# A change to a kernel

A Trainium2 kernel in Tile. Each change is traced through the code before it is run; then its result is given, and at the end why.

## The inputs

From the reference program:

~~~python
D_MODEL = 1024
BATCH = 1
SEQ = 2048
DEPTH = 1
DEC_BATCH = 8
DEC_SEQ = 4
PAST_LEN = 8192
PAGE_SIZE = 128
ATTN_WIDTH = D_MODEL // 2
SSM_WIDTH = D_MODEL - ATTN_WIDTH
HEAD_DIM = 64
N_HEADS = ATTN_WIDTH // HEAD_DIM
N_KV_HEADS = 2
GQA_GROUP = N_HEADS // N_KV_HEADS
KV_WIDTH = N_KV_HEADS * HEAD_DIM
WINDOW = 128
BLOCK = WINDOW
GROUP_CH = 16
N_GROUPS = SSM_WIDTH // GROUP_CH
STATE = 64
IN_WIDTH = ATTN_WIDTH + 2 * KV_WIDTH + SSM_WIDTH
D_FF = 2688
CONV_W = 3
EPS = 1e-5
DT_MIN = 1e-3
DT_MAX = 1e-1
MASK_VALUE = -1e30
kernel_name = "hymba_swa_s5_convffn_step"
_first_inputs = setup_inputs
_narrow_inputs = setup_inputs
~~~

The reference program's inputs, by name, type and shape:

~~~text
x_prompt: float32 [1, 2048, 1024]
x_sample: float32 [8, 4, 1024]
cache_k_win: float32 [1, 8, 128, 2, 64]
cache_v_win: float32 [1, 8, 128, 2, 64]
state_ssm_re: float32 [1, 8, 32, 64]
state_ssm_im: float32 [1, 8, 32, 64]
state_conv: float32 [1, 8, 2, 5376]
norm_mix: float32 [1, 1024]
w_in: float32 [1, 1024, 1280]
sinks: float32 [1, 8]
lam_re: float32 [1, 32, 64]
lam_im: float32 [1, 32, 64]
log_step: float32 [1, 32]
b_re: float32 [1, 32, 64, 16]
b_im: float32 [1, 32, 64, 16]
c_re: float32 [1, 32, 16, 64]
c_im: float32 [1, 32, 16, 64]
d_skip: float32 [1, 512]
w_glu: float32 [1, 512, 512]
b_glu: float32 [1, 512]
g_attn: float32 [1, 512]
g_ssm: float32 [1, 512]
w_out: float32 [1, 1024, 1024]
norm_ffn: float32 [1, 1024]
w_up: float32 [1, 1024, 5376]
conv_w: float32 [1, 3, 5376]
conv_b: float32 [1, 5376]
w_down: float32 [1, 2688, 1024]
norm_final: float32 [1024]
~~~

## The kernel

This version passes the check below. Parts that the changes do not touch are left out, as marked.

~~~python
import math
from contextlib import ExitStack, nullcontext
import numpy as np
import concourse.bass as bass
import concourse.tile as tile
from concourse import mybir
F32 = mybir.dt.float32
F32R = mybir.dt.float32r
BF16 = mybir.dt.bfloat16
AF = mybir.ActivationFunctionType
ALU = mybir.AluOpType
AX = mybir.AxisListType
PSUM = bass.MemoryType.PSUM
DRAM = bass.MemoryType.DRAM
P = 128
D = 1024
SEQ = 2048
DB = 8
DS = 4
NSMP = DB * DS
TOK = SEQ + NSMP
KD = D // P
DFF = 2688
NF = DFF // P
NG = 32
NPAIR = NG // 2
NC = SEQ // 8
CU = NC + 2 * DB
CY = NC + DB
EPS = 1e-5
MASK = -1e30
KS = NC + NSMP
MAGIC = 1.5 * 2.0**23
TILES = [(0, 288)] + [(288 + 256 * i, 256) for i in range(7)]
TILES3 = [(260 * i, 260) for i in range(8)]
CB = 10
TILESD = [[(0, 512), (512, 512)], [(1024, 448), (1472, 352), (1824, 256)]]
DLATE, ULATE = 3, 2
YB = 1
FINLOW = -35
HP = 0
MIDDLE = 5
XP = 0
ORDER = """
# ... lines 45 to 52 left out
WOAT = 9
GELQ = lambda nc: (nc.sync, nc.scalar)[GELQI]
GELQI = 0
BDVE = 13
PTACT = ((1, 1), (1, 1))
HPD = 90
UPRE = 0
WOE = ((1, 1), (1, 1), (1, 1), (1, 1), (1, 1))
GLULO = (1, 0, 0, 0)
GB = (6, 3)
WGF = (0, 1)
def _split_const(value, bits):
    m, e = math.frexp(value)
    hi = math.ldexp(round(m * 2**bits) / 2**bits, e)
    return hi, value - hi
class Ctx:
    pass
def split(nc, hi, lo, src, hi_eng, lo_eng):
    i = nc.scalar.copy(hi, src) if hi_eng is nc.scalar else hi_eng.tensor_copy(hi, src)
    return i.ins, lo_eng.tensor_tensor(lo, src, hi.bitcast(F32), ALU.subtract).ins
def mm3(nc, ps, w, x, first, last):
    nc.tensor.matmul(ps, w[0], x[0], start=first, stop=False)
    nc.tensor.matmul(ps, w[0], x[1], start=False, stop=False)
    nc.tensor.matmul(ps, w[1], x[0], start=False, stop=last)
def rstd(c, pool, ps_pool, pstag, ss, n, ones, nm):
    nc = c.nc
    ps = ps_pool.tile([P, 512], F32, tag=pstag, name=f"st_{nm}")
    nc.tensor.matmul(ps[:, :n], ones, ss, start=True, stop=True)
    ln = pool.tile([P, n], F32, tag="ln", name=f"ln_{nm}")
    nc.scalar.activation(ln, ps[:, :n], AF.Ln, bias=c.eps)
    r0 = pool.tile([P, n], F32, tag="r0", name=f"r0_{nm}")
    c.last_exp = nc.scalar.activation(r0, ln, AF.Exp, scale=-0.5).ins
    t = pool.tile([P, n], F32, tag="rt", name=f"t_{nm}")
    nc.vector.scalar_tensor_tensor(t, ps[:, :n], EPS, r0, ALU.add, ALU.mult)
    nc.vector.scalar_tensor_tensor(t, t, -0.5, r0, ALU.mult, ALU.mult)
    r = pool.tile([P, n], F32, tag="rs", name=f"rs_{nm}", bufs=2)
    nc.vector.scalar_tensor_tensor(r, t, 1.5, r0, ALU.add, ALU.mult)
    return r
def rstd_psum(c, pool, ps, ss, n, ones, nm, out=None):
    nc = c.nc
    ps = ps[:, :n]
    nc.tensor.matmul(ps, ones, ss, start=True, stop=True)
    r0 = pool.tile([P, n], F32, tag="r0", name=f"r0_{nm}")
    nc.scalar.activation(r0, ps, AF.Ln, bias=c.eps)
    nc.scalar.activation(r0, r0, AF.Exp, scale=-0.5)
    r = ps if out is None else out
    nc.vector.scalar_tensor_tensor(r, ps, EPS, r0, ALU.add, ALU.mult)
    nc.vector.scalar_tensor_tensor(r, r, -0.5, r0, ALU.mult, ALU.mult)
    nc.vector.scalar_tensor_tensor(r, r, 1.5, r0, ALU.add, ALU.mult)
    return r
def sumsq(c, pool, xs, n, nm, eng=None):
    nc = c.nc
    ss = pool.tile([P, n], F32, tag="ss", name=f"ss_{nm}", bufs=2)
    nc.scalar.activation(ss, xs[0], AF.Square)
    for k, x in enumerate(xs[1:]):
        sq = pool.tile([P, n], F32, tag="sq", name=f"sq_{nm}_{k}", bufs=3)
        nc.scalar.activation(sq, x, AF.Square)
        (eng or nc.vector).tensor_tensor(ss, ss, sq, ALU.add)
    return ss
def sumsq_psum(c, pool, ps, xs, n, nm):
    nc = c.nc
    ps = ps[:, :n]
    nc.scalar.activation(ps, xs[0], AF.Square)
    for k, x in enumerate(xs[1:]):
        sq = pool.tile([P, n], F32, tag="sq", name=f"sq_{nm}_{k}", bufs=3)
        nc.scalar.activation(sq, x, AF.Square)
        nc.vector.tensor_tensor(ps, ps, sq, ALU.add)
    ss = pool.tile([P, n], F32, tag="ss", name=f"ss_{nm}", bufs=2)
    nc.scalar.copy(ss, ps)
    return ss
def load_split_w(c, pool, raw_pool, src, nk, cols, nm, lo_eng=None, hi_eng=None):
    nc = c.nc
    v = src.rearrange("(k p) n -> p k n", p=P)
    out = {}
    for m in cols:
        hi = pool.tile([P, nk, P], F32R, tag=f"{nm}h{m}", name=f"{nm}h{m}")
        lo = pool.tile([P, nk, P], F32R, tag=f"{nm}l{m}", name=f"{nm}l{m}")
        raw = raw_pool.tile([P, KD, P], F32, tag="wur", name=f"{nm}raw{m}")[:, 0:nk]
        nc.sync.dma_start(raw, v[:, :, m * P : m * P + P])
        split(nc, hi, lo, raw, hi_eng or nc.scalar, lo_eng or nc.gpsimd)
        out[m] = (hi, lo)
    return out
def fexp(c, pool, x, n, nm):
    nc, v = c.nc, c.nc.vector
    k = pool.tile([P, n], F32, tag="fe_k", name=f"k_{nm}")
    v.tensor_scalar(k, x, 1.0 / math.log(2.0), MAGIC, ALU.mult, ALU.add)
    v.tensor_scalar(k, k, -MAGIC, None, ALU.add)
    p2 = pool.tile([P, n], BF16, tag="fe_p", name=f"p2_{nm}")
    nc.scalar.activation(p2, k, AF.Exp, scale=math.log(2.0))
    hi, lo = _split_const(math.log(2.0), 12)
    f = pool.tile([P, n], F32, tag="fe_f", name=f"f_{nm}")
    v.scalar_tensor_tensor(f, k, -hi, x, ALU.mult, ALU.add)
    v.scalar_tensor_tensor(f, k, -lo, f, ALU.mult, ALU.add)
    q = pool.tile([P, n], F32, tag="fe_q", name=f"q_{nm}")
# ... lines 147 to 149 left out
    out = pool.tile([P, n], F32, tag=f"fe_o{nm}", name=f"o_{nm}")
    v.scalar_tensor_tensor(out, q, 1.0, p2, ALU.add, ALU.mult)
    return out
def cmul(c, pool, dr, di, ar, ai, br, bi, shape, nm, eng=None):
    v = eng or c.nc.gpsimd
    t1 = pool.tile([P] + shape, F32, tag="cm1", name=f"c1_{nm}")
    t2 = pool.tile([P] + shape, F32, tag="cm2", name=f"c2_{nm}")
    t3 = pool.tile([P] + shape, F32, tag="cm3", name=f"c3_{nm}")
    t4 = pool.tile([P] + shape, F32, tag="cm4", name=f"c4_{nm}")
    v.tensor_tensor(t1, ar, br, ALU.mult)
    v.tensor_tensor(t2, ai, bi, ALU.mult)
    v.tensor_tensor(t3, ar, bi, ALU.mult)
    v.tensor_tensor(t4, ai, br, ALU.mult)
    v.tensor_tensor(dr, t1, t2, ALU.subtract)
    v.tensor_tensor(di, t3, t4, ALU.add)
def renorm(c, pool, r, i, shape, nm):
    v = c.nc.gpsimd
    t1 = pool.tile([P] + shape, F32, tag="cm1", name=f"n1_{nm}")
    t2 = pool.tile([P] + shape, F32, tag="cm2", name=f"n2_{nm}")
    v.tensor_tensor(t1, r, r, ALU.mult)
    v.tensor_tensor(t2, i, i, ALU.mult)
    v.tensor_tensor(t1, t1, t2, ALU.add)
    v.tensor_scalar(t1, t1, -0.5, 1.5, ALU.mult, ALU.add)
    v.tensor_tensor(r, r, t1, ALU.mult)
    v.tensor_tensor(i, i, t1, ALU.mult)
# ... lines 175 to 188 left out
def sincos(c, pool, th, n):
    v = c.nc.vector
    names = ("k", "x", "z", "s", "co", "m", "am", "cq", "t")
    k, x, z, s, co, m, am, cq, t = (pool.tile([P, n], F32, tag=f"sc_{i}", name=f"sc_{i}") for i in names)
# ... lines 193 to 216 left out
    cs = pool.tile([P, n], F32, tag="cs", name="cs")
    sn = pool.tile([P, n], F32, tag="sn", name="sn")
# ... lines 219 to 225 left out
def s5_params(c, keep, pool):
    nc, v, a = c.nc, c.nc.vector, c.a
    N = NG + NPAIR
    prm = pool.tile([P, 3, N], F32, tag="prm", name="prm")
# ... lines 230 to 232 left out
    av = pool.tile([P, N], F32, tag="av", name="av")
    v.tensor_tensor(av, lre, dt, ALU.mult)
    th = pool.tile([P, N], F32, tag="th", name="th")
# ... lines 236 to 241 left out
    pr = keep.tile([P, N, 9], F32, tag="pr", name="pr")
    pi = keep.tile([P, N, 9], F32, tag="pi", name="pi")
# ... lines 244 to 254 left out
    prv = [keep.tile([P, NG, 8], F32, tag=f"prv{i}", name=f"prv{i}") for i in range(2)]
# ... lines 256 to 260 left out
    f = [pool.tile([P, NG], F32, tag=f"ff{i}", name=f"ff{i}") for i in range(6)]
# ... lines 262 to 276 left out
    nsfr = pool.tile([P, NG], F32, tag="nsfr", name="nsfr")
    nsfi = pool.tile([P, NG], F32, tag="nsfi", name="nsfi")
    v.tensor_scalar(nsfr, fr, c.sgn, -1.0, ALU.mult, ALU.mult)
    v.tensor_scalar(nsfi, fi, c.sgn, -1.0, ALU.mult, ALU.mult)
    b1, b2 = (pool.tile([P, NG, 16], F32, tag=f"b{i}", name=f"b{i}") for i in range(2))
    sc1, kc2 = (keep.tile([P, NG, 16], F32, tag=f"sc{i}", name=f"sc{i}") for i in range(2))
# ... lines 283 to 286 left out
    bb1 = keep.tile([P, NG, 16], F32, tag="bb1", name="bb1")
    bb2 = keep.tile([P, NG, 16], F32, tag="bb2", name="bb2")
    t = pool.tile([P, NG, 16], F32, tag="bbt", name="bbt")
# ... lines 290 to 298 left out
    c.dsk = keep.tile([P, NG], F32, tag="dsk", name="dsk")
# ... lines 300 to 302 left out
    r8 = keep.tile([P, NPAIR], F32, tag="r8", name="r8")
# ... lines 304 to 307 left out
    def squared(wr, wi, nm):
        orr = pool.tile([P, NPAIR], F32, tag=f"w{nm}r", name=f"w{nm}r")
        oi = pool.tile([P, NPAIR], F32, tag=f"w{nm}i", name=f"w{nm}i")
        cmul(c, pool, orr, oi, wr, wi, wr, wi, [NPAIR], f"w{nm}")
        renorm(c, pool, orr, oi, [NPAIR], f"w{nm}")
        return orr, oi
# ... lines 314 to 316 left out
    c.fine = [keep.tile([P, NPAIR, 16], F32, tag=f"fine{i}", name=f"fine{i}") for i in range(2)]
    c.coarse = [keep.tile([P, NPAIR, 16], F32, tag=f"coarse{i}", name=f"coarse{i}") for i in range(2)]
# ... lines 319 to 323 left out
    h0 = pool.tile([P, 2, NPAIR, DB], F32, tag="h0p", name="h0p")
    nc.sync.dma_start(h0, a["h0pair"])
    c.h4 = [keep.tile([P, NPAIR, DB], F32, tag=f"h4{i}", name=f"h4{i}") for i in range(2)]
# ... lines 327 to 329 left out
    c.h0s = keep.tile([P, NG, DB], F32, tag="h0s", name="h0s")
    nc.sync.dma_start(c.h0s, a["h0st"])
    c.fin = [keep.tile([P, NPAIR, 1 + DB], F32, tag=f"fin{i}", name=f"fin{i}") for i in range(2)]
def s5_pair(c, pool, ps, gp, uscr, yscr):
    nc, v, gq = c.nc, c.nc.vector, c.nc.gpsimd
    gs = slice(2 * gp, 2 * gp + 2)
    nm = f"s{gp}"
    u = pool.tile([P, 2, CU], F32, tag="u", name=f"u_{nm}", bufs=2)
    nc.sync.dma_start(u, uscr[gs].rearrange("g p c -> p g c"))
    cl = pool.tile([P, 2, 9, 16], F32, tag="cl", name=f"cl_{nm}", bufs=2)
    ct = pool.tile([P, 2, 9, 16], F32, tag="ct", name=f"ct_{nm}")
    vv = pool.tile([P, 2, 8, 16], F32, tag="vv", name=f"vv_{nm}")
# ... lines 342 to 350 left out
    pk = ps.tile([P, 512], F32, tag="w", name=f"pk_{nm}")
# ... lines 352 to 356 left out
    wk = pool.tile([P, 4, P], F32, tag="wk", name=f"wk_{nm}")
# ... lines 358 to 362 left out
    tp = pool.tile([P, 2, P], F32, tag="tp", name=f"tp_{nm}", bufs=2)
# ... lines 364 to 368 left out
    er = pool.tile([P, 16, 16], F32, tag="er", name=f"er_{nm}")
    ei = pool.tile([P, 16, 16], F32, tag="ei", name=f"ei_{nm}")
# ... lines 371 to 373 left out
    t1 = pool.tile([P, 16, 16], F32, tag="a1", name=f"et1_{nm}")
    t2 = pool.tile([P, 16, 16], F32, tag="a2", name=f"et2_{nm}")
# ... lines 376 to 383 left out
    pre = ps.tile([P, 512], F32, tag="w", name=f"pre_{nm}")
    pim = ps.tile([P, 512], F32, tag="w", name=f"pim_{nm}")
    for i, pt in enumerate((pre, pim)):
        for g in range(2):
            nc.tensor.matmul(pt[64 * g : 64 * g + 64, 0:CU], wk[:, g, 64 * i : 64 * i + 64], u[:, g, :],
                             start=True, stop=True)
    a1 = pool.tile([P, NC], F32, tag="a1", name=f"a1_{nm}")
    a2 = pool.tile([P, NC], F32, tag="a2", name=f"a2_{nm}")
    a3 = pool.tile([P, NC], F32, tag="a3", name=f"a3_{nm}")
    a4 = pool.tile([P, NC], F32, tag="a4", name=f"a4_{nm}")
# ... lines 394 to 398 left out
    v.tensor_tensor(a3, a3, a4, ALU.subtract)
    for i, pt in enumerate((pre, pim)):
        v.tensor_tensor(c.fin[i][:, gp, 1 : 1 + DB], c.h4[i][:, gp, :], pt[:, CY:CU], ALU.add)
    x = pool.tile([P, 2, NC], F32, tag="x", name=f"x_{nm}")
# ... lines 403 to 415 left out
    xr = pool.tile([P, 2, CY], F32, tag="xr", name=f"xr_{nm}", bufs=2)
# ... lines 417 to 422 left out
    ysb = pool.tile([P, 2, CY], F32, tag="ysb", name=f"ysb_{nm}", bufs=YB)
    for g in range(2):
        py = ps.tile([P, 512], F32, tag="w", name=f"py_{nm}_{g}")
        nc.tensor.matmul(py[:, 0:CY], tp[:, g, :], u[:, g, 0:CY], start=True, stop=False)
        nc.tensor.matmul(py[:, 0:CY], cl[:, g, 1:9].rearrange("p t h -> p (t h)"), xr[:, g, :],
                         start=False, stop=True)
        nc.scalar.copy(ysb[:, g], py[:, 0:CY])
    nc.sync.dma_start(yscr[gs].rearrange("g p c -> p g c"), ysb)
    yield 1.9
def softmax(c, pool, s, m, nh, sink, tag):
    nc, v = c.nc, c.nc.vector
    ngm = pool.tile([P, nh], F32, tag="ngm", name=f"ngm_{tag}")
    v.tensor_scalar(ngm, m, -1.0, None, ALU.mult)
    den = pool.tile([P, nh], F32, tag="den", name=f"den_{tag}")
    for h in range(nh):
        nc.scalar.activation(s[:, h], s[:, h], AF.Exp, bias=ngm[:, h : h + 1], accum_out=den[:, h : h + 1])
    es = pool.tile([P, nh], F32, tag="es", name=f"es_{tag}")
    v.tensor_tensor(es, sink, ngm, ALU.add)
    nc.scalar.activation(es, es, AF.Exp)
    v.tensor_tensor(den, den, es, ALU.add)
    v.reciprocal(den, den)
    for h in range(nh):
        nc.gpsimd.tensor_scalar(s[:, h], s[:, h], den[:, h : h + 1], 1.0, ALU.mult, ALU.mult)
def attention_block(c, pool, ps, b, qhl, kpad, vprev, vcur, ascr):
    nc, v = c.nc, c.nc.vector
    kb = qb = (b % 2) * P
    ss, pts = [], {}
    for kv in range(2):
        nm = f"b{b}_{kv}"
        s = pool.tile([P, 4, 256], F32, tag="s", name=f"s_{nm}", bufs=4)
        m = pool.tile([P, 4], F32, tag="m", name=f"m_{nm}", bufs=3)
        if b == 0:
            v.memset(s[:, :, 0:P], MASK)
        for hh in range(2):
            pt = ps.tile([P, 512], F32, tag="sc", name=f"sc_{nm}_{hh}")
            for h2 in range(2):
                j = 2 * hh + h2
                q = [qhl[i][:, j, qb : qb + P] for i in range(2)]
                k = [kpad[i][:, kv, kb : kb + 256] for i in range(2)]
                mm3(nc, pt[:, 256 * h2 : 256 * h2 + 256], q, k, True, True)
            for h2 in range(2):
                j = 2 * hh + h2
                lo = P if b == 0 else 0
                with c.tc.high_priority(offset=HP):
                    v.tensor_tensor_reduce(s[:, j, lo:256], pt[:, 256 * h2 + lo : 256 * h2 + 256],
                                           c.bias[:, 4 * kv + j, lo:256], 1.0, c.sink[:, 4 * kv + j : 4 * kv + j + 1],
                                           ALU.add, ALU.max, m[:, j : j + 1])
        softmax(c, pool, s, m, 4, c.sink[:, 4 * kv : 4 * kv + 4], nm)
        ss.append(s)
        yield 1.4
    for kv in range(2):
        nm = f"b{b}_{kv}"
        for ch in range(2):
            tp = ps.tile([P, 512], F32, tag="w", name=f"tp_{nm}_{ch}")
            for j in range(4):
                nc.tensor.transpose(tp[:, P * j : P * j + P], ss[kv][:, j, P * ch : P * ch + P], c.ident)
            pT = pool.tile([P, 512], F32, tag="pT", name=f"pT_{nm}_{ch}", bufs=4)
            if PTACT[kv][ch] and b < BDVE:
                nc.scalar.copy(pT, tp)
            else:
                v.tensor_copy(pT, tp)
            pts[kv, ch] = pT
        yield 0.9
    o_ps = ps.tile([P, 512], F32, tag="w", name=f"o_{b}")
    for ch, vt in ((0, vprev), (1, vcur)):
        for kv in range(2):
            nc.tensor.matmul(o_ps[64 * kv : 64 * kv + 64, :], vt[:, 64 * kv : 64 * kv + 64], pts[kv, ch],
                             start=(ch == 0), stop=(ch == 1))
    o = pool.tile([P, 4, P], F32, tag="o", name=f"osb_{b}", bufs=1)
    nc.scalar.copy(o, o_ps.rearrange("p (j q) -> p j q", j=4))
    nc.sync.dma_start(ascr[:, 0:4, NSMP + b * P : NSMP + b * P + P], o)
    yield 1.9
def sample_loads(c, pool, kf):
    nc, v, a = c.nc, c.nc.vector, c.a
    kc = pool.tile([P, 4, KS], F32, tag="kc", name="kc")
    nc.sync.dma_start(kc[:, :, 0:256], a["kcache"])
    v.tensor_copy(kc[:, :, 256:KS], kf.unsqueeze(1).broadcast_to((P, 4, NSMP)))
    vc = pool.tile([P, DB, P], F32, tag="vc", name="vc")
    nc.sync.dma_start(vc, a["cache_v"])
    bias = pool.tile([P, 2, KS], F32, tag="sbias", name="sbias")
    nc.sync.dma_start(bias, a["bias_s"])
    sink = pool.tile([P, 2], F32, tag="ssink", name="ssink")
    nc.sync.dma_start(sink, a["sink_s"])
    return kc, vc, bias, sink
def sample_attention(c, pool, ps, qs, vf, loads, ascr):
    nc, v = c.nc, c.nc.vector
    kc, vc, bias, sink = loads
    vtp = ps.tile([P, 512], F32, tag="w", name="vtp_s")
    nc.tensor.transpose(vtp[0:NSMP, 0:P], vf, c.ident)
    vn = pool.tile([NSMP, P], F32, tag="vn", name="vn")
    v.tensor_copy(vn, vtp[0:NSMP, 0:P])
    s = pool.tile([P, 2, KS], F32, tag="ssc", name="ssc")
    m = pool.tile([P, 2], F32, tag="sm", name="sm")
    for kv in range(2):
        pt = ps.tile([P, 512], F32, tag="sc", name=f"ssc_{kv}")
        r = slice(64 * kv, 64 * kv + 64)
        for pr in range(4):
            nc.tensor.matmul(pt[32 * pr : 32 * pr + 32, 0:KS], qs[r, pr].rearrange("p j t -> p (j t)"), kc[r, pr, :],
                             start=True, stop=True, tile_position=(64 * kv, 32 * pr))
        v.tensor_tensor_reduce(s[:, kv, :], pt[:, 0:KS], bias[:, kv, :], 1.0, sink[:, kv : kv + 1],
                               ALU.add, ALU.max, m[:, kv : kv + 1])
    softmax(c, pool, s, m, 2, sink, "smp")
    yield 2.2
    pts = []
    for kv in range(2):
        tp = ps.tile([P, 512], F32, tag="w", name=f"tps_{kv}")
        for ch in range(2):
            nc.tensor.transpose(tp[:, P * ch : P * ch + P], s[:, kv, P * ch : P * ch + P], c.ident)
        nc.tensor.transpose(tp[0:NSMP, 256:384], s[:, kv, 256:KS], c.ident)
        pT = pool.tile([P, 2, P], F32, tag=f"spT{kv}", name=f"spT_{kv}")
        v.tensor_copy(pT, tp[:, 0:256].rearrange("p (c q) -> p c q", c=2))
        pN = pool.tile([NSMP, P], F32, tag=f"spN{kv}", name=f"spN_{kv}")
        v.tensor_copy(pN, tp[0:NSMP, 256:384])
        pts.append((pT, pN))
    yield 0.8
    o_ps = ps.tile([P, 512], F32, tag="w", name="o_s")
    for kv in range(2):
        pT, pN = pts[kv]
        r = slice(64 * kv, 64 * kv + 64)
        nc.tensor.matmul(o_ps[r, 0:P], vn[:, r], pN, start=True, stop=False)
        for pr in range(4):
# ... lines 544 to 546 left out
    o = pool.tile([P, 4, 4, 8], F32, tag="so", name="so")
# ... lines 548 to 550 left out
def scaled_hi(c, pool, xtiles, g, n, nm):
    out = []
    for k, x in enumerate(xtiles):
        hi = pool.tile([P, n], F32R, tag="hhi", name=f"hh_{nm}_{k}", bufs=16)
        c.nc.scalar.activation(hi, x, AF.Copy, scale=g[:, k : k + 1])
        out.append(hi)
    return out
def lo_tiles(pool, n, nm):
    t = [pool.tile([P, 2, n], F32R, tag="hlo", name=f"hl_{nm}_{k}", bufs=8) for k in range(0, KD, 2)]
    return t, [t[k // 2][:, k % 2, :] for k in range(KD)]
def body(tc, a):
# ... lines 562 to 564 left out
    def pool(name, side, bufs=1):
        p = tc.tile_pool(name=name, bufs=bufs, side=side, reuse_waits="tile")
        return p.__enter__(), lambda: p.__exit__(None, None, None)
    def psum(name, bufs, side="left"):
        p = tc.tile_pool(name=name, bufs=bufs, space=PSUM, side=side)
        return p.__enter__(), lambda: p.__exit__(None, None, None)
    def after_preload():
        return tc.issue_after(tc.keep_in_program_order(nc.scalar.preload_act_table_set("natural_log_exp_and_others")).ins)
    with ExitStack() as top:
        top.enter_context(tc.manual_schedule(engines={mybir.EngineType.PE}))
        dram = top.enter_context(tc.tile_pool(name="scr", bufs=1, space=DRAM))
        uscr = dram.tile([NG, P, CU], F32, tag="uscr", name="uscr")
        yscr = dram.tile([NG, P, CY], F32, tag="yscr", name="yscr")
        gscr = dram.tile([P, 4, TOK], F32, tag="gscr", name="gscr")
        mscr = dram.tile([P, KD, TOK], F32, tag="mscr", name="mscr")
        x2scr = dram.tile([P, KD, TOK], F32, tag="x2scr", name="x2scr")
        h2scr = dram.tile([P, KD, TOK], F32, tag="h2scr", name="h2scr")
        actscr = dram.tile([P, NF, 2, TOK], F32, tag="actscr", name="actscr")
        t2scr = dram.tile([P, 2, 4, 262], F32, tag="t2scr", name="t2scr")
        qscr = dram.tile([P, 2, 2, 4, 2, 262], F32, tag="qscr", name="qscr")
        loscr = dram.tile([P, KD, TOK], F32, tag="loscr", name="loscr")
        rscr = dram.tile([1, TOK], F32, tag="rscr", name="rscr")
        cst = top.enter_context(tc.tile_pool(name="cst", bufs=1, side="left"))
        vec = cst.tile([P, 3 * KD + 12], F32, tag="vec", name="vec")
# ... lines 589 to 592 left out
        hb_glu = cst.tile([P, 4], F32, tag="hb", name="hb")
        nc.gpsimd.tensor_scalar(hb_glu, b_glu, 0.5, 1.0, ALU.mult, ALU.mult)
        ones = {}
        for dim in (1024, 512):
            ones[dim] = cst.tile([P, P], F32, tag=f"ones{dim}", name=f"ones{dim}")
            nc.vector.memset(ones[dim], 1.0 / dim)
        c.eps = cst.tile([P, 1], F32, tag="eps", name="eps")
# ... lines 600 to 610 left out
        ps, ps_close = psum("p1ps", 6)
        pst, pst_close = psum("p1st", 2)
        def load_x(t0, n, nm):
            xs = []
            for k in range(0, KD, 2):
                x = xh.tile([P, 2, n], F32, tag="x", name=f"x{nm}_{k}", bufs=4)
                nc.sync.dma_start(x, xTv[:, k : k + 2, t0 : t0 + n])
                xs += [x[:, 0, :], x[:, 1, :]]
            return xs
        uperm = [p1u.tile([P, 8, CU], F32, tag=f"up{m}", name=f"up{m}") for m in (3, 2, 1, 0)][::-1]
# ... lines 621 to 635 left out
        def prep2(it):
            t0, n = TILES[it]
            xs = load_x(t0, n, f"2_{it}")
            tiles, lo = lo_tiles(xh, n, f"p2_{it}")
            for k, t in enumerate(tiles):
                nc.sync.dma_start(t.bitcast(F32), loscr[:, 2 * k : 2 * k + 2, t0 : t0 + n])
            return list(zip(scaled_hi(c, xh, xs, g_mix, n, f"p2_{it}"), lo))
        nxt = prep1(0)
        c.ident = cst.tile([P, P], F32, tag="ident", name="ident")
        nc.sync.dma_start(c.ident, a["ident"])
        c.sgn = cst.tile([P, 1], F32, tag="sgn", name="sgn")
        nc.sync.dma_start(c.sgn, a["sgn"])
        c.dmask = keep.tile([16, 16], F32, tag="dmask", name="dmask")
# ... lines 649 to 652 left out
        for it, (t0, n) in enumerate(TILES):
# ... lines 654 to 658 left out
            for m in range(4):
                pt = ps.tile([P, 512], F32, tag="pj", name=f"u_{it}_{m}")
                for k in range(KD):
                    mm3(nc, pt[:, :n], [w[:, k, :] for w in wu[m]], hl[k], k == 0, k == KD - 1)
                pts.append(pt)
                if m == 1:
                    r = rstd(c, p1, pst, "st", ss, n, ones[1024], f"p1_{it}")
                    if it:
                        nc.sync.dma_start(rscr[:, rlast[0] : rlast[0] + rlast[1]], rlast[2][0:1, :])
                    rlast = (t0, n, r)
            ns = NSMP if it == 0 else 0
            c0 = (t0 + ns - NSMP) // 8
            for m, pt in enumerate(pts):
                nc.vector.tensor_tensor(uperm[m][:, :, c0 : c0 + 32].rearrange("p s c -> p c s"),
                                        pt[:, ns:n].rearrange("p (c s) -> p c s", s=8),
# ... lines 674 to 684 left out
        for _ in params:
# ... lines 686 to 702 left out
        att, att_close = pool("att", "left", 2)
# ... lines 704 to 707 left out
        def q_tiles(it):
            return [att.tile([P, 4, 256], F32R, tag=f"q{i}", name=f"q{i}_{it}") for i in range(2)]
        qfirst = q_tiles(0)
        class PS:
            @staticmethod
            def tile(shape, dt, tag, name):
                return (psa if tag == "sc" else psw).tile(shape, dt, tag=tag, name=name)
        class Raw:
            @staticmethod
            def tile(shape, dt, tag, name):
                return att.tile(shape, dt, tag="s", name=name, bufs=4)
        c.bias = kvp.tile([P, 8, 256], BF16, tag="bias", name="bias")
        for i in range(2):
            bias = Raw.tile([P, 4, 256], F32, "s", f"braw{i}")
            nc.sync.dma_start(bias, a["bias"][:, 4 * i : 4 * i + 4])
            nc.vector.tensor_copy(c.bias[:, 4 * i : 4 * i + 4], bias)
        c.sink = kvp.tile([P, 8], F32, tag="sink", name="sink")
        nc.sync.dma_start(c.sink, a["sink"])
        kpads = []
        for i in range(2):
            kp = [kvp.tile([P, 2, 384], F32R, tag=f"kp{i}{j}", name=f"kp{i}{j}") for j in range(2)]
            for t in kp:
                f = t.bitcast(F32)
                nc.gpsimd.memset(f[64:128, 0, :], 0.0)
                nc.gpsimd.memset(f[0:64, 1, :], 0.0)
                if i == 0:
                    nc.gpsimd.memset(f[0:64, 0, 0:P], 0.0)
                    nc.gpsimd.memset(f[64:128, 1, 0:P], 0.0)
            kpads.append(kp)
        vzero = kvp.tile([P, P], F32, tag="vtok", name="vtok_z", bufs=5)
        nc.gpsimd.memset(vzero, 0.0)
        st = Ctx()
        st.vprev = vzero
        st.nxt, st.later = nxt, later
        st.wo, st.gel, st.y, st.samples = {}, {}, {}, True
        def qkv_tile(it):
            t0, n = TILES[it]
            ns = n - 256
            hl = st.nxt
            r = xh.tile([P, n], F32, tag="r", name=f"r2_{it}", bufs=1)
            nc.sync.dma_start(r, rscr[:, t0 : t0 + n].broadcast_to((P, n)))
            if it + 1 < len(TILES):
                st.nxt = st.later or prep2(it + 1)
                st.later = None
            qhl = q_tiles(it) if it else qfirst
            if ns:
                st.qs = kvp.tile([P, 4, 4, 8], F32, tag="qs", name="qs")
                st.ks = kvp.tile([P, NSMP], F32, tag="ks", name="ks")
                st.vs = kvp.tile([P, NSMP], F32, tag="vs", name="vs")
            kp, kq = kpads[it % 2], kpads[(it + 1) % 2]
            vts = []
            st.out = (qhl, kp, vts)
            def transpose_v(f):
                for b in range(2):
                    tp = PS.tile([P, 512], F32, tag="w", name=f"vt_{it}_{b}")
                    nc.tensor.transpose(tp[:, 0:P], f[:, b * P : b * P + P], c.ident)
                    vt = kvp.tile([P, P], F32, tag="vtok", name=f"vtok_{it}_{b}", bufs=5)
                    nc.scalar.copy(vt, tp[:, 0:P])
                    vts.append(vt)
            vf = None
            for m in (5, 4, 0, 1, 2, 3):
                pt = psj.tile([P, 512], F32, tag="pj", name=f"qkv_{it}_{m}")
                for k in range(KD):
                    mm3(nc, pt[:, :n], [w[:, k, :] for w in wq[m]], hl[k], k == 0, k == KD - 1)
                if m == 0:
                    transpose_v(vf)
                f = kvp.tile([P, 256], F32, tag="qkvf", name=f"f_{it}_{m}", bufs=2)
                if m < 4:
                    nc.vector.scalar_tensor_tensor(f, pt[:, ns:n], 0.125, r[:, ns:n], ALU.mult, ALU.mult)
                    split(nc, qhl[0][:, m, :], qhl[1][:, m, :], f, nc.scalar, nc.gpsimd)
                    if ns:
                        nc.vector.scalar_tensor_tensor(st.qs[:, :, m, :], pt[:, 0:ns].rearrange("p (r t) -> p r t", r=4),
# ... lines 780 to 790 left out
                if m == 4:
                    for kv in range(2):
                        rr = slice(64 * kv, 64 * kv + 64)
                        split(nc, kp[0][rr, kv, P:384], kp[1][rr, kv, P:384], f[rr, :], nc.scalar, nc.vector)
                        if it > 0:
                            for i in range(2):
                                nc.gpsimd.tensor_copy(kp[i][rr, kv, 0:P], kq[i][rr, kv, 256:384])
                else:
                    vf = f
                yield 2.65
        def attention_tile(it, out):
            qhl, kp, vts = out
            gens = []
            for b in range(2):
                gens.append(attention_block(c, att, PS, 2 * it + b, qhl, kp, st.vprev, vts[b], mscr))
                st.vprev = vts[b]
            return gens
        def load_wo(m, p, hi_eng, lo_eng):
            tags = ("wuh", "wul") if p is st.wp else (f"woh{m}", f"wol{m}")
            w = [p.tile([P, KD, P], F32R, tag=t, name=f"wo{i}{m}", bufs=3 if p is st.wp else 1) for i, t in enumerate(tags)]
            r = st.wp.tile([P, KD, P], F32, tag="wur", name=f"wor{m}")
            nc.sync.dma_start(r, a["w_out"].rearrange("(k p) n -> p k n", p=P)[:, :, m * P : m * P + P])
            split(nc, *w, r, hi_eng, lo_eng)
            st.wo[m] = w
        def load_y(m, eng):
            st.y[m] = st.yp.tile([P, 8, CY], F32, tag="y", name=f"y_{m}", bufs=2)
            for g in range(8):
                eng.dma_start(st.y[m][16 * g : 16 * g + 16], yscr[8 * m + g].rearrange("(t h) c -> h t c", h=16))
        def gelu(m):
            y = st.y[m]
            for i in range(4):
                o = 0 if i else NSMP
                gt = st.yp.tile([P, 512 + NSMP], F32, tag="gt", name=f"gt_{m}_{i}", bufs=4)
                nc.scalar.activation(gt[:, o : o + 512].rearrange("p (c t) -> p c t", t=8),
                                     y[:, :, 64 * i : 64 * i + 64].rearrange("p t c -> p c t"), AF.Gelu_apprx_tanh)
                if o:
                    nc.scalar.activation(gt[:, 0:o].rearrange("p (b t) -> p b t", t=4),
                                         y[:, 0:4, NC:CY].rearrange("p t b -> p b t"), AF.Gelu_apprx_tanh)
                t0 = NSMP + 512 * i - o
                GELQ(nc).dma_start(gscr[:, m, t0 : t0 + 512 + o], gt[:, 0 : 512 + o])
        def load_gel(it):
            t0, n = TILES3[it]
            gt = st.gl2.tile([P, 4, n], F32, tag="gel", name=f"gel_{it}", bufs=GB[1])
            nc.sync.dma_start(gt, gscr[:, :, t0 : t0 + n])
            return gt
# ... lines 836 to 856 left out
        def merged_sums(it, p3):
            t0, n = TILES3[it]
            mt = []
            for k in range(0, KD, 4):
                t = p3.tile([P, 4, n], F32, tag="mt", name=f"mt_{it}_{k}", bufs=2)
                nc.sync.dma_start(t, mscr[:, k : k + 4, t0 : t0 + n])
                mt += [t[:, i, :] for i in range(4)]
            return mt, [sumsq(c, p3, mt[4 * h : 4 * h + 4], n, f"m{h}_{it}", nc.gpsimd) for h in range(2)]
        def merged_norm(it, mt, ss, ps_pool, tag, keep=False):
# ... lines 866 to 868 left out
            for half in range(2):
                if keep:
                    pt = ps_pool.tile([P, 512], F32, tag=tag, name=f"st_m{half}_{it}")
# ... lines 872 to 874 left out
                for k in range(4 * half, 4 * half + 4):
                    f = p3.tile([P, n], F32, tag="mf", name=f"mf_{it}_{k}", bufs=2)
                    nc.vector.scalar_tensor_tensor(f, mt[k], g_mrg[:, k : k + 1], r, ALU.mult, ALU.mult)
                    h = p3.tile([P, n], F32R, tag="mhi", name=f"mh_{it}_{k}", bufs=8)
                    l = p3.tile([P, n], F32R, tag="mlo", name=f"ml_{it}_{k}", bufs=8)
# ... lines 880 to 882 left out
        def glu_tiles():
            for it, (t0, n) in enumerate(TILES3):
# ... lines 885 to 887 left out
                for m in range(4):
                    h = st.gl2.tile([P, n], F32R, tag="ghi", name=f"ghi_{it}_{m}", bufs=GB[0])
                    l = st.gl2.tile([P, n], F32R, tag="glo", name=f"glo_{it}_{m}", bufs=GB[0])
                    split(nc, h, l, st.gel[it][:, m, :], nc.scalar, (nc.gpsimd, nc.vector)[GLULO[m]])
                    ghl.append((h, l))
                for m in range(4):
                    pt = st.glups.tile([P, 512], F32, tag="pj", name=f"glu_{it}_{m}")
                    for k in range(4):
                        mm3(nc, pt[:, :n], [x[:, k, :] for x in st.wg[m]], ghl[k], k == 0, k == 3)
                    sg = st.gl2.tile([P, n], F32, tag="sg", name=f"sg_{it}_{m}", bufs=3)
# ... lines 898 to 909 left out
        def qkv_steps():
            for it in range(len(TILES)):
                for i, _ in enumerate(qkv_tile(it)):
                    if i == 5:
                        for b, g in enumerate(attention_tile(it, st.out)):
                            steps[f"a{2 * it + b}"] = g
                    yield
        def after_s5():
            s5_close()
            st.yp, st.yp_close = pool("y", "left")
            for m in range(2):
                load_y(m, nc.sync)
        def gelus():
            for m in range(4):
                gelu(m)
                if m < 2:
                    load_y(m + 2, GELQ(nc))
                yield
        def samples():
            st.yp_close()
            smp, smp_close = pool("smp", "left")
            g = sample_attention(c, smp, PS, st.qs, st.vs, sample_loads(c, smp, st.ks), mscr)
            yield
            for i, _ in enumerate(g):
                if i == 2:
                    smp_close()
                    st.samples = False
                yield
# ... lines 938 to 962 left out
        for nm in ("k", "v"):
# ... lines 964 to 970 left out
        W = 262
        wp = st.wp
        def stage(pool, tag, ti, k, step, nm):
            t, n = TILES3[ti]
            s = pool.tile([P, 2, W], F32, tag=tag, name=f"{nm}_{ti}_{k}", bufs=8 if tag == "xo" else None)
            for o, t, n in [(0, 0, NSMP), (NSMP + 2, NSMP, n - NSMP)] if ti == 0 else [(0, t - 2, W)]:
                nc.sync.dma_start(s[:, :, o : o + n], h2scr[:, k : k + step + 1 : step, t : t + n])
            if ti == 0:
                nc.vector.memset(s[:, :, NSMP : NSMP + 2], 0.0)
            return s
        def hi_lo(pool, shape, nm, gi):
            return [pool.tile([P] + shape, F32R, tag=f"{nm}{i}", name=f"{nm}{i}_{gi}") for i in "hl"]
        def load_first(gi, sub, pool, tag):
            x0 = ffn.x0[sub] = hi_lo(ha, [KD, W], f"x0{sub}", gi)
            for k in range(0, KD, 2):
                s = stage(pool, tag, 4 * gi + sub, k, 1, "hs")
                split(nc, *[t[:, k : k + 2] for t in x0], s, nc.scalar, (nc.vector, nc.gpsimd)[k % 4 // 2])
                yield
        def early_sums(pool, sub, k):
            b0 = stage(pool, "b0", sub, k, 4, "es0")
            b1 = stage(pool, "b1", 2 + sub, k, 4, "es1")
            t2 = pool.tile([P, W], F32, tag="t2", name=f"est_{sub}_{k}")
            g = nc.gpsimd
            g.tensor_tensor(b0[:, 0], b1[:, 0], b0[:, 0], ALU.subtract)
            g.tensor_tensor(t2, b1[:, 1], b0[:, 0], ALU.subtract)
            g.tensor_tensor(b1[:, 0], b1[:, 1], b1[:, 0], ALU.subtract)
            g.tensor_tensor(b0[:, 1], b0[:, 1], t2, ALU.subtract)
            nc.sync.dma_start(t2scr[:, sub, k], t2)
            nc.sync.dma_start(qscr[:, sub, 1, k], b1)
            nc.sync.dma_start(qscr[:, sub, 0, k], b0)
        with after_preload():
# ... lines 1002 to 1007 left out
            def ffn_norm(it, xs, ss):
                t0, n = TILES3[it]
                out = ffn.c2.tile([P, 2, W], F32, tag="c2", name="r_f")[:, 0, :n] if it == len(TILES3) - 1 else None
                r = rstd_psum(c, p3b, pst.tile([P, 512], F32, tag="st", name=f"st_f_{it}"), ss, n, ones[1024], f"f_{it}", out)
                for k in range(KD):
                    h = xs[k]
                    nc.vector.scalar_tensor_tensor(h, xs[k], g_ffn[:, k : k + 1], r, ALU.mult, ALU.mult)
                    nc.sync.dma_start(h2scr[:, k, t0 : t0 + n], h)
            def begin_ffn():
# ... lines 1017 to 1023 left out
                for sub in range(2):
                    t2 = ffn.t2[sub] = hi_lo(ffn.hc, [4, W], f"t2{sub}", 0)
                    for k in range(0, 4, 2):
                        s = ffn.c2.tile([P, 2, W], F32, tag="c2", name=f"t2r_{sub}_{k}")
# ... lines 1028 to 1030 left out
            for it, (t0, n) in enumerate(TILES3):
# ... lines 1032 to 1036 left out
                for m in range(KD):
                    xm = p3b.tile([P, n], F32, tag="xm", name=f"xm_{it}_{m}", bufs=15)
                    nc.sync.dma_start(xm, xTv[:, m, t0 : t0 + n])
                    pt = ps.tile([P, 512], F32, tag="mm", name=f"wo_{it}_{m}")
# ... lines 1041 to 1058 left out
                bank = pst.tile([P, 512], F32, tag="st", name=f"ssp_f_{it}")
# ... lines 1060 to 1068 left out
        def finish_front():
            nonlocal hb, xp, psv, hb_close, xp_close, psv_close
            with after_preload():
                ffn_norm(*old)
            pst_close()
            p3b_close()
            hb, hb_close = pool("fhb", "left")
            xp, xp_close = pool("fxo", "left")
            psv, psv_close = zip(*[psum(f"fpv{i}", 1) for i in range(2)])
            load_q(0)
        hb = xp = psv = hb_close = xp_close = psv_close = None
        def stages(gi, sub, k, nm):
            b0 = stage(xp, "xo", 4 * gi + sub, k, 4, f"{nm}0")
            b1 = stage(xp, "xo", 4 * gi + 2 + sub, k, 4, f"{nm}1")
            t2 = xp.tile([P, 2, W], F32, tag="xo", name=f"{nm}t_{gi}_{sub}_{k}", bufs=8)[:, 0]
            v = nc.vector
            v.tensor_tensor(b0[:, 0], b1[:, 0], b0[:, 0], ALU.subtract)
            v.tensor_tensor(t2, b1[:, 1], b0[:, 0], ALU.subtract)
            return b0, b1, t2
        def load_sums(gi, sub):
            q1, t2 = ffn.q1[sub], ffn.t2[sub] = hi_lo(hd, [2, 4, W], f"q1{sub}", gi), hi_lo(ffn.hc, [4, W], f"t2{sub}", gi)
            for k in range(4):
                b0, b1, s = stages(gi, sub, k, "hs1")
                nc.vector.tensor_tensor(b1[:, 0], b1[:, 1], b1[:, 0], ALU.subtract)
                split(nc, *[t[:, k] for t in t2], s, nc.scalar, nc.vector)
                split(nc, *[t[:, :, k] for t in q1], b1, nc.scalar, (nc.gpsimd, nc.vector)[k % 2])
                yield
        def load_last(gi, sub):
            q0 = ffn.q0[sub] = hi_lo(hb, [2, 4, W], f"q0{sub}", gi)
            for k in range(4):
                b0, b1, s = stages(gi, sub, k, "hs2")
                nc.vector.tensor_tensor(b0[:, 1], b0[:, 1], s, ALU.subtract)
                split(nc, *[t[:, :, k] for t in q0], b0, nc.scalar, (nc.gpsimd, nc.vector)[k % 2])
                yield
        def load_wup(gi, j):
            lo_eng = nc.gpsimd
            raws = []
            for half in range(2):
                r = (sp if j % 2 else wp).tile([P, KD, P], F32, tag="wur", name=f"wur_{gi}_{j}_{half}", bufs=2)
# ... lines 1108 to 1110 left out
            def pair(src, nm):
                n = src.shape[1]
                h = wp.tile([P, KD, P], F32R, tag="wuh", name=f"wh{nm}_{gi}_{j}", bufs=3)[:, 0:n]
                l = wp.tile([P, KD, P], F32R, tag="wul", name=f"wl{nm}_{gi}_{j}", bufs=3)[:, 0:n]
                split(nc, h, l, src, nc.scalar, lo_eng)
                return [[t[:, i : i + 4] for t in (h, l)] for i in range(0, n, 4)]
            a11, a12 = pair(v, "v")
            s1 = sp.tile([P, 4, P], F32, tag="s1", name=f"s1_{gi}_{j}")
            s24 = sp.tile([P, KD, P], F32, tag="s24", name=f"s24_{gi}_{j}")
# ... lines 1120 to 1127 left out
        cw = wp.tile([P, 2 * NF, 4], F32, tag="cw", name="cw", bufs=1)
        nc.sync.dma_start(cw, a["convwb"])
        ws = load_wup(0, 0)
        def load_q(i):
            for sub in range(2):
                q = (ffn.q0, ffn.q1)[i][sub] = hi_lo((hb, hd)[i], [2, 4, W], f"q{i}{sub}", 0)
                for k in range(4):
                    s = c2.tile([P, 2, W], F32, tag="c2", name=f"q{i}r_{sub}_{k}")
                    nc.sync.dma_start(s, qscr[:, sub, i, k])
                    with nullcontext() if i else tc.high_priority(offset=HPD):
                        split(nc, *[t[:, :, k] for t in q], s, nc.scalar, nc.gpsimd if i else (nc.gpsimd, nc.vector)[k % 2])
        load_q(1)
        tailp = up.tile([P, 2 * NF, 2], F32, tag="tailp", name="tailp", bufs=1)
        tailv = a["o_tail"].rearrange("p (h j) t -> p h j t", h=2)
        prev = up.tile([P, 2 * NF, DB, 2], F32, tag="prev", name="prev", bufs=1)
        nc.sync.dma_start(prev, a["cprev"])
        wide = lambda i: cw[:, :, i : i + 1].broadcast_to((P, 2 * NF, DB))
        pt = c2.tile([P, 2 * NF, DB], F32, tag="c2", name="prevt")
# ... lines 1146 to 1152 left out
        def conv(ti, j, half, pt, cc):
# ... lines 1154 to 1164 left out
            if ns:
                tl = up.tile([P, NSMP], F32, tag="tl", name=f"tl_{j}_{half}")
# ... lines 1167 to 1181 left out
        def unit(gi, j, ws, begin, mid):
# ... lines 1183 to 1185 left out
            v = nc.vector
            def products(banks, x, ys, start=True):
                for pt, y in zip(banks, ys):
                    for k in range(4):
                        for i, (p, q) in enumerate(((0, 0), (0, 1), (1, 0))):
                            nc.tensor.matmul(pt[:, :W], x[p][:, k], y[q][:, k], start=start and k + i == 0,
                                             stop=k == 3 and i == 2, skip_group_check=True)
            def banks(pools, nm, tag):
                return [pools[s].tile([P, 512], F32, tag=tag, name=f"{nm}_{gi}_{j}_{s}") for s in subs]
            def cc(ti):
                return c2.tile([P, 2, W], F32, tag="c2", name=f"cc_{ti}_{j}")
            chain = banks((psx, psx), "ux", "ux")
            ca, cb = ([c2.tile([P, 2, W], F32, tag="c2", name=f"c{i}_{gi}_{j}_{s}") for s in subs] for i in "ab")
# ... lines 1199 to 1215 left out
            for s in subs:
                if mid and s:
                    mid()
                p3 += [psv[s].tile([P, 512], F32, tag="u3", name=f"u3_{gi}_{j}_{s}")]
# ... lines 1220 to 1240 left out
        def dt(shape, dtype, name):
            return c2.tile([P, 2 * W], dtype, tag="c2", name=name)[:, : shape[1]]
        class DP:
            @staticmethod
            def tile(shape, dtype, tag, name, bufs=None):
                if tag in ("ss", "rs"):
                    return xp.tile([P, 512], dtype, tag=tag, name=name, bufs=1)[:, : shape[1]]
                return dt(shape, dtype, name)
        def finish(t0, n, xs, first):
# ... lines 1250 to 1252 left out
            ps = psv[1].tile([P, 512], F32, tag="u3", name=f"st_fo_{t0}")[:, :n]
            nc.tensor.matmul(ps, ones[1024], ss, start=True, stop=True)
            r0 = DP.tile([P, n], F32, "ss", f"r0_fo_{t0}")
            r = DP.tile([P, n], F32, "rs", f"rs_fo_{t0}")
# ... lines 1257 to 1266 left out
        def load_wd(gi, j, t0):
            if j in wds:
                return wds[j]
            r = (sp if j % 2 else wp).tile([P, KD, P], F32, tag="wur", name=f"wdr_{t0}_{j}", bufs=2).rearrange("p k n -> p (k n)")
            nc.sync.dma_start(r, a["w_down"][j * P : j * P + P, :])
            if gi and j < 14:
                if j in (4, 5):
                    w = [ffn.hc.tile([P, D], F32R, tag=f"t2{j - 4}{i}", name=f"wd{i}_{j}") for i in "hl"]
                else:
                    i = j if j < 4 else j - 6
                    pl, nm = ((ha, "x0"), (hd, "q1"), (hb, "q0"))[0 if j < 4 else 1 + i // 4]
                    t = pl.tile([P, 2, D], F32R, tag=f"{nm}{i % 4 // 2}{'hl'[i % 2]}", name=f"wd_{j}")
                    w = [t[:, 0], t[:, 1]]
                wds[j] = w
            else:
                w = [wp.tile([P, KD, P], F32R, tag=f"wu{i}", name=f"wd{i}_{t0}_{j}", bufs=3).rearrange("p k n -> p (k n)") for i in "hl"]
            ffn.last_act, ffn.last_pool = split(nc, *w, r, nc.scalar, nc.gpsimd)
            return w
        def load_a(j, t0, n):
            hl = [dt([P, n], F32R, f"a{i}_{t0}_{j}") for i in "hl"]
            for i, t in enumerate(hl):
                ffn.last_sp = nc.sync.dma_start(t.bitcast(F32), actscr[:, j, 1 - i, t0 : t0 + n]).ins
            return hl
        def down(gi, beside):
            old = None
            for ti, (t0, n) in enumerate(TILESD[gi]):
# ... lines 1293 to 1296 left out
                def one(i, m):
                    if m not in pts:
                        pl, tag = ((psx, "ux"), (psu, "u2"), (psv[0], "u3"), (psv[1], "u3"))[max(0, m - 2) // 2 if m < 6 else m - 4]
                        pts[m] = pl.tile([P, 512], F32, tag=tag, name=f"dn_{t0}_{m}")
                    mm3(nc, pts[m][:, :n], [w[:, m * P : m * P + P] for w in ahl[i][1]], ahl[i][0], i == 0, i == NF - 1)
# ... lines 1302 to 1325 left out
                for m in range(KD):
                    x = xp.tile([P, 2 * W], F32, tag="xo", name=f"xo_{t0}_{m}", bufs=8)[:, :n]
# ... lines 1328 to 1334 left out
        def prepare(gi):
            for sub in range(2):
                yield from load_first(gi, sub, xp, "xo")
            for f in (load_sums, load_last):
                for sub in range(2):
                    yield from f(gi, sub)
        def load_ahead():
            for f in range(2):
                ffn.first[f] = load_a(f, *TILESD[gi][0])
        def last_norm():
            next(last, None)
# ... lines 1346 to 1383 left out
        for kv in range(2):
# ... lines 1385 to 1393 left out
def layout(i):
# ... lines 1395 to 1412 left out
    rn = lambda v: np.tile(v.T, (2, 1))
# ... lines 1414 to 1419 left out
    f["dskip"] = np.tile(i["d_skip"][0].reshape(NG, 16).T, (8, 1))
# ... lines 1421 to 1429 left out
    f["sink"] = np.tile(sk[None, :], (P, 1))
    f["sink_s"] = np.stack([np.tile(np.repeat(sk[4 * kv : 4 * kv + 4], 8), 4) for kv in range(2)], axis=1)
    return {k: np.ascontiguousarray(v, dtype=v.dtype) for k, v in f.items()}
OUTS = {
# ... lines 1434 to 1454 left out
def kernel(**inputs):
    import concourse.bacc as _bacc
    from concourse.bass_utils import run_bass_kernel_spmd as _run
    nc = _bacc.Bacc("TRN2", target_bir_lowering=False, num_devices=1)
    arrays = layout(inputs)
    aps = {k: nc.dram_tensor(f"in_{k}", v.shape, mybir.dt.from_np(v.dtype), kind="ExternalInput").ap() for k, v in arrays.items()}
    for k, s in OUTS.items():
        aps[k] = nc.dram_tensor(k, s, F32, kind="ExternalOutput").ap()
    with tile.TileContext(nc) as tc:
        body(tc, aps)
    r = _run(nc, [{f"in_{k}": v for k, v in arrays.items()}], core_ids=[0])
    return results({k: r.results[0][k] for k in OUTS})
~~~

## The check

Each version is built for the chip and then run in the instruction-level simulator with its race detector on. The run must end, and the outputs must be finite and agree with the reference within bounds. A version can fail by a data race, a semaphore race, a deadlock, NaN or inf, wrong values, a read of memory that it has not written, or a refusal by the build. The simulator fills memory that was never written with NaN and refuses most reads of bytes that still belong to an earlier tile. Tile gives a tile its slot at its first write; tiles of one tag take their slots in the order in which the code first writes them, while other ready work may be reordered; a deadlock over slots is found when the kernel is built.

## Change 1, to the kernel above

~~~diff
--- before.py
+++ after.py
@@ -446,20 +446,24 @@
 def attention_block(c, pool, ps, b, qhl, kpad, vprev, vcur, ascr):
     nc, v = c.nc, c.nc.vector
     kb = qb = (b % 2) * P
-    ss, pts = [], {}
+    ss, ms, pts = [], [], {}
     for kv in range(2):
         nm = f"b{b}_{kv}"
         s = pool.tile([P, 4, 256], F32, tag="s", name=f"s_{nm}", bufs=4)
-        m = pool.tile([P, 4], F32, tag="m", name=f"m_{nm}", bufs=3)
+        ms.append(pool.tile([P, 4], F32, tag="m", name=f"m_{nm}", bufs=8))
         if b == 0:
             v.memset(s[:, :, 0:P], MASK)
-        for hh in range(2):
-            pt = ps.tile([P, 512], F32, tag="sc", name=f"sc_{nm}_{hh}")
-            for h2 in range(2):
-                j = 2 * hh + h2
-                q = [qhl[i][:, j, qb : qb + P] for i in range(2)]
-                k = [kpad[i][:, kv, kb : kb + 256] for i in range(2)]
-                mm3(nc, pt[:, 256 * h2 : 256 * h2 + 256], q, k, True, True)
+        ss.append(s)
+    for hh in range(2):
+        sc = [ps.tile([P, 512], F32, tag="sc", name=f"sc_b{b}_{kv}_{hh}") for kv in range(2)]
+        for h2 in range(2):
+            for i, (x, y) in enumerate(((0, 0), (0, 1), (1, 0))):
+                for kv in range(2):
+                    r = slice(64 * kv, 64 * kv + 64)
+                    nc.tensor.matmul(sc[kv][:, 256 * h2 : 256 * h2 + 256], qhl[x][r, 2 * hh + h2, qb : qb + P],
+                                     kpad[y][r, kv, kb : kb + 256], start=i == 0, stop=i == 2, tile_position=(64 * kv, 0))
+        for kv in range(2):
+            s, m, pt = ss[kv], ms[kv], sc[kv]
             for h2 in range(2):
                 j = 2 * hh + h2
                 lo = P if b == 0 else 0
@@ -467,8 +471,8 @@
                     v.tensor_tensor_reduce(s[:, j, lo:256], pt[:, 256 * h2 + lo : 256 * h2 + 256],
                                            c.bias[:, 4 * kv + j, lo:256], 1.0, c.sink[:, 4 * kv + j : 4 * kv + j + 1],
                                            ALU.add, ALU.max, m[:, j : j + 1])
-        softmax(c, pool, s, m, 4, c.sink[:, 4 * kv : 4 * kv + 4], nm)
-        ss.append(s)
+            if hh:
+                softmax(c, pool, s, m, 4, c.sink[:, 4 * kv : 4 * kv + 4], f"b{b}_{kv}")
         yield 1.4
     for kv in range(2):
         nm = f"b{b}_{kv}"
@@ -726,13 +730,10 @@
         kpads = []
         for i in range(2):
             kp = [kvp.tile([P, 2, 384], F32R, tag=f"kp{i}{j}", name=f"kp{i}{j}") for j in range(2)]
-            for t in kp:
+            for t in kp if i == 0 else ():
                 f = t.bitcast(F32)
-                nc.gpsimd.memset(f[64:128, 0, :], 0.0)
-                nc.gpsimd.memset(f[0:64, 1, :], 0.0)
-                if i == 0:
-                    nc.gpsimd.memset(f[0:64, 0, 0:P], 0.0)
-                    nc.gpsimd.memset(f[64:128, 1, 0:P], 0.0)
+                nc.gpsimd.memset(f[0:64, 0, 0:P], 0.0)
+                nc.gpsimd.memset(f[64:128, 1, 0:P], 0.0)
             kpads.append(kp)
         vzero = kvp.tile([P, P], F32, tag="vtok", name="vtok_z", bufs=5)
         nc.gpsimd.memset(vzero, 0.0)
~~~

### Trace

1. The diff, hunk by hunk.
   - `attention_block` head: adds list `ms`. `m` goes from `bufs=3` to `bufs=8`, and both `s` (tag "s", `bufs=4`) and both `m` tiles are created before any score.
   - Score loop: now outer over `hh`, with two PSUM tiles of tag "sc" per trip. The matmuls are on 64 partitions with `tile_position=(64*kv, 0)`, and kv alternates innermost.
   - Reduce loop: over kv, reading `ss[kv], ms[kv], sc[kv]`.
   - `softmax` runs only when `hh` is 1, and `yield 1.4` is now once per `hh`.
   - `kpads`: the memsets of the opposite halves are gone, and those of columns 0:P in the proper halves stay for `i == 0` only. Tags kp00 to kp11.

2. Head layout. Is the half-row product the same sum? Previously `qhl[i][:, j, ...]` met `kpad[i][:, kv, ...]`, with `f[64:128, 0, :]` and `f[0:64, 1, :]` zero. So for kv=0 only rows 0:64 contributed, and for kv=1 only rows 64:128. The new `r = slice(64 * kv, 64 * kv + 64)` picks exactly those rows of both operands. `mm3` multiplied (w0,x0), (w0,x1), (w1,x0); the new tuple gives `qhl[0]*kpad[0]`, `qhl[0]*kpad[1]`, `qhl[1]*kpad[0]`. The same three terms in the same order; only zero products vanish.

3. Accumulation flags. b=0, hh=0, h2=0: the issue order is kv0 start, kv1 start, kv0, kv1, kv0 stop, kv1 stop. Does the kv1 start clear kv0's written bits? The Trainium skill's PSUM page says `first_mm` clears one 2 KiB bank on the written quadrants. `[P, 512]` F32 is 2048 bytes, one whole bank, and `sc[0]` and `sc[1]` are two live tiles, so two banks. For h2=1 the start falls in the same bank as the finished h2=0 group: bits are cleared, data in columns 0:256 stay, and no further matmul adds there. The last trip (hh=1, h2=1) is the same on two new tiles.

4. Row tiles in parallel. kv0 uses array rows 0 to 63 and kv1 rows 64 to 127, which may overlap in time. The skill's PSUM page warns that TensorE writes from different row tiles into one bank collide. Does any bank receive both? Within one `hh`, each row tile writes only its own bank. Across trips a "sc" slot may pass from a kv0 tile to a kv1 tile, but the new tile waits for the release of the old one. Its readers, the `tensor_tensor_reduce` instructions, themselves waited for the matmuls. So a change of row tile in a bank has a completed read between. The two h2 groups of one bank use one row tile. No collision is found.

5. Operand legality. Stationary: 64 partitions from 0 or 64, 128 columns. Moving: the same partitions, 256 columns. Output: partitions 0:128 from 0, so column position 0. Row position 64*kv equals the start partition of both operands, as the skill's TensorE page requires. Both operands are F32R, and 256 fp32 outputs stay in half a bank. `sample_attention` already takes 64-row operands at `tile_position=(64 * kv, 32 * pr)`, in F32. The Trainium skill does not say that float32r is barred from a 64-row tile; the forced col_grp it mentions is harmless with M=128. A small doubt remains.

6. PSUM slots. Two "sc" tiles are now written before either is read. With one slot, `sc[1]`'s first matmul would wait for a release of `sc[0]`, whose last matmul stands behind it on PE, kept in program order by `manual_schedule`. That would deadlock. The count of `psa` is in left-out lines, so it is not known. With two or more slots, hh=0 takes two, and hh=1 takes them again once the DVE reads end; those reads need no later PE work of this trip.

7. SBUF slots of "s". In the first step a block now holds two `s` slots where it held one; at the end of step two it holds two, as before. With two blocks scored and untransposed the total is 4, equal to `bufs=4`. Could a third block start its first step between the two transposes of an older one? It would find one slot free and need two. `ORDER` is left out, so the exact interleave is not visible. `attention_tile` creates two generators per tile, and consecutive blocks fit. "m" has 8 slots against at most two per block, and growth is five slots of 16 data bytes each.

8. Do reads of `s` and `m` find written bytes? hh=0 writes j=0,1 and hh=1 writes j=2,3 of both kv. `softmax` is under `if hh:`, after all four. For b=0, `lo=P` leaves columns 0:P of `s`, covered by `v.memset(s[:, :, 0:P], MASK)` for each kv. `ss` is filled once per kv, so `ss[kv]` in the transposes is right.

9. DVE against PE in a bank: the reduces of `sc[kv]` are traced after both h2 groups of that bank, and bank-level tracking orders them behind its last matmul. The kv1 matmuls may still run then, but in the other bank.

10. Removed memsets. kp tiles of i=0, it=0: columns P:384 of `[rr, kv]` come from `split`, and columns 0:P come from the remaining memsets of `f[0:64, 0, 0:P]` and `f[64:128, 1, 0:P]`. Block 0 reads 0:256, block 1 reads 128:384, all written. kp of i=1, it=1: `split` writes P:384 and `tensor_copy(kp[i][rr, kv, 0:P], kq[i][rr, kv, 256:384])` writes the rest. it=2 goes back to i=0 with the same copy, and it=7 uses i=1. Does any read still touch the opposite halves? The printed readers are the new matmuls with `r`, the copy with `rr` and the subtract in `split`, which reads `hi` back, also with `rr`; none does.

11. Later overwrites. Before, kpad and q were last read in step two of the block (kv=1); now also in step two (hh=1). The number of yields remains two of 1.4, two of 0.9, one of 1.9. So the hidden schedule places `qkv_tile` writes on the same side of the last read, and the new kv=0 reads in step two touch tiles whose kv=1 half was already read there. Values stay those of the right tile.

12. Weighing. No printed line gives a fault. The riskiest new access is the pair of concurrent row-tile matmuls, closed by `sc = [ps.tile([P, 512], ...) for kv in range(2)]`, which gives each row tile its own bank. What remains is slot count: `psa` and `ORDER` are unseen, and a shortage there would show as a deadlock at build. The forecast is a pass.

Verdict before the run: it passes the check (chance of passing: 84 in 100).

### Result

The version passed the check. It also gave the right result on a Trainium2 chip.

## Why change 1 passed

A near version deadlocked:

~~~text
DeadlockException: Deadlock detected!
Tile m_b13_1_6463 (needed by I-6480, InstCustomDveAnt from kernel.py::471) is waiting for a slot of tag 'm' of pool 'att' (bufs=3); all of that tag's slots are held by m_b12_0_6399, m_b12_1_6401, m_b13_0_6461.
Tile sc_b12_1_1_6519 (needed by I-6521, InstMatmult from kernel.py::463) is waiting for a slot of tag 'sc' of pool 'p2pa' (bufs=2); all of that tag's slots are held by sc_b12_0_1_6518, sc_b13_1_0_6465.
If the tiles on a line above must be live at the same time, raise bufs= for their tag or give some of them another tag.
  line 1464, in kernel: with tile.TileContext(nc) as tc:
~~~

From that version to this one:

~~~diff
--- before.py
+++ after.py
@@ -451,5 +451,5 @@
         nm = f"b{b}_{kv}"
         s = pool.tile([P, 4, 256], F32, tag="s", name=f"s_{nm}", bufs=4)
-        ms.append(pool.tile([P, 4], F32, tag="m", name=f"m_{nm}", bufs=3))
+        ms.append(pool.tile([P, 4], F32, tag="m", name=f"m_{nm}", bufs=8))
         if b == 0:
             v.memset(s[:, :, 0:P], MASK)
~~~

The place where it could most easily have broken is the life of the `m` tiles. Each block now writes `m` for both kv at `hh=0`, and `softmax` reads them only under `if hh:`. Both therefore stay held across `yield 1.4`. Before the change, `softmax` read `m` in the same step that wrote it.

Blocks 12 and 13 overlap and need four `m` slots. The near version has three, held by m_b12_0, m_b12_1 and m_b13_0. The reduce into m_b13_1 (I-6480) waits, so sc_b13_1_0, which it reads, keeps one of the two `sc` slots. sc_b12_0_1 holds the other, so sc_b12_1_1 (I-6521) gets none. Block 12's second trip cannot finish. Its `softmax` then releases neither m_b12 tile, which closes the cycle.

`name=f"m_{nm}", bufs=8` removes the first wait: the reduce runs, the `sc` slot frees and PE goes on.

The deciding rule comes from the message: all tiles of a tag live at once need slots, or `bufs` must be raised or some of them given another tag. The near version was refused at build, so it gives no program for a chip. This version passed the check and gave the right result on the chip.

The trace in hindsight. The forecast was right. Step 7 came closest to what decided it: "m" has "8 slots against at most two per block", so the overlapping pair needs four. It did not follow how a short `m` tag stalls the DVE reduce and, through it, an `sc` slot. Step 6 considered only PSUM slots, and step 12 ranked the concurrent row tiles as the riskiest access. 

Steps 6, 7 and 11 rested on the left-out `psa` count and `ORDER`. The near version's message gives `sc` two slots and shows blocks 12 and 13 overlapping. The pass settles the slot doubts of steps 6, 7 and 12. The chip result settles step 5's doubt about F32R on 64-row tiles for this kernel.

To carry over. When a loop swap makes tiles live across a yield in interleaved generators, count every tag's slots over all overlapping blocks, the small SBUF statistics included, and ask whether a reader stalled on one tag holds a PSUM slot that the release needs.
